# A change to a kernel

A Trainium2 kernel in Tile. Each change is traced through the code before it is run; then its result is given, and at the end why.

## The inputs

From the reference program:

~~~python
D_MODEL = 1024
BATCH = 1
SEQ = 512
DEPTH = 2
D_FF = 2816
DN_ALPHA = (2.0 * DEPTH) ** 0.25
DN_BETA = (8.0 * DEPTH) ** -0.25
LN_EPS = 1e-5
N_MOD = 9
RG_WIDTH = D_MODEL
RG_BLOCKS = 16
RG_BLOCK = RG_WIDTH // RG_BLOCKS
CONV_W = 4
RG_C = 8.0
GLA_HEADS = 4
GLA_DK = (D_MODEL // 2) // GLA_HEADS
GLA_DV = D_MODEL // GLA_HEADS
GLA_RANK = 16
GLA_TAU = 16.0
GLA_CHUNK = 64
EVEN_SPLITS = (RG_WIDTH, RG_WIDTH, GLA_HEADS * GLA_DK, GLA_HEADS * GLA_DK,
               GLA_HEADS * GLA_DV, GLA_HEADS * GLA_DV, GLA_RANK)
EVEN_OFFSETS = tuple(int(o) for o in np.cumsum(EVEN_SPLITS)[:-1])
EVEN_IN = sum(EVEN_SPLITS)
EVEN_MIX = RG_WIDTH + GLA_HEADS * GLA_DV
MLA_HEADS = 8
MLA_NOPE = 128
MLA_ROPE = 64
MLA_V = 128
MLA_Q_RANK = 256
MLA_KV_RANK = 128
MLA_QBLOCK = 128
ROPE_THETA = 10000.0
ODD_IN = MLA_Q_RANK + MLA_KV_RANK + MLA_ROPE
N_EVEN = (DEPTH + 1) // 2
N_ODD = DEPTH // 2
F32 = jnp.float32
GRID_W = 64
CTX_LEN = 256
HEAD_DIM = 64
D_CONV = 512
CONV_K = 31
def setup_inputs(seed=0):
    out = dict(first_inputs(seed))
    for name, value in second_inputs(seed + 1).items():
        if name != "x":
            out[name + "_2"] = value
    return out
def setup_inputs(seed=0):
    import zlib
    import numpy as np
    out = dict(_drawn_inputs(seed))
    spreads = {}
    factors = {'mod_b': 5.251,
     'conv_b': 7.623,
     'rg_ba': 8.0,
     'rg_bx': 8.0,
     'gla_wa2': 3.562,
     'gla_ba': 8.0,
     'gla_norm_g': 8.0,
     'q_norm_g': 8.0,
     'kv_norm_g': 8.0,
     'ctx_2': 4.102,
     'norm_g_2': 8.0,
     'b_ada_2': 5.991,
     'conv_b_2': 8.0,
     'cln_g_2': 8.0,
     'cln_b_2': 8.0,
     'na_q_norm_2': 8.0,
     'na_k_norm_2': 8.0,
     'na_rpb_2': 8.0,
     'wa_q_norm_2': 8.0,
     'wa_k_norm_2': 8.0,
     'wa_sink_2': 8.0}
    for name, (base, spread) in spreads.items():
        noise = np.random.default_rng([zlib.crc32(name.encode()), seed]).standard_normal(out[name].shape)
        drawn = base * np.exp(spread * noise) if base else spread * noise
        out[name] = jnp.asarray(drawn.astype(out[name].dtype))
    for name, factor in factors.items():
        out[name] = (out[name] * factor).astype(out[name].dtype)
    return out
~~~

## The kernel

This version passes the check below. Parts that the changes do not touch are left out, as marked.

~~~python
import math
from contextlib import ExitStack, nullcontext
import numpy as np
import concourse.bass as bass
import concourse.tile as tile
from concourse import mybir
from concourse.masks import make_identity
from concourse._compat import with_exitstack
F32 = mybir.dt.float32
F32R = mybir.dt.float32r
I32 = mybir.dt.int32
U8 = mybir.dt.uint8
# ... lines 13 to 16 left out
P = 128
D = 1024
KT = 8
S = 512
# ... lines 21 to 27 left out
class Core:
# ... lines 29 to 50 left out
    def tick(self):
        self.now += 1
        for e in [e for e in self.pipe if e[0] <= self.now]:
            try:
                e[0] = self.now + next(e[1])
            except StopIteration:
                self.pipe.remove(e)
    def push(self, gen):
        lag = next(gen)
        self.tick()
        self.pipe.append([self.now + lag, gen])
    def drain(self):
        while self.pipe:
            self.tick()
    def pop_tail(self, n=1):
        for _ in range(n):
# ... lines 67 to 71 left out
    def nm(self, s):
        self.n += 1
        return f"{s}_{self.n}"
    def pst(self):
        return self.ps.tile([P, 512], F32, tag="ps", name=self.nm("ps"))
    def bg_step(self, n=1):
        for _ in range(n):
# ... lines 79 to 84 left out
    def bg_flush(self, upto=None):
        while self.bg:
            g = self.bg.pop(0)
            for _ in g:
# ... lines 89 to 94 left out
    def split(self, src, hi, lo):
        nc = self.nc
        nc.scalar.activation(hi, src, AF.Copy)
        return nc.vector.tensor_tensor(lo, src, hi.bitcast(F32), op=ALU.subtract).ins
# ... lines 99 to 195 left out
        sl = slice(t * P, (t + 1) * P)
# ... lines 197 to 239 left out
    def tok_out(self, w, nk, act, fin, tail=4, order=None, gate=None):
        self.bg_flush()
        gate = gate()
        ps = [[self.pst(), self.pst()] for _ in range(NT)]
# ... lines 244 to 256 left out
        for k0 in range(0, nk, 2):
            bs = self.wrows(w, order[k0] * P, gate=gate)
            for i, b in enumerate(bs):
                k = k0 + i
                a = act(order[k])
                self.tick()
                if k >= nk - tail:
                    held.append((k, a, b))
# ... lines 265 to 273 left out
    def ffn(self, w_in, w_out, fin, gate):
        nc, tc = self.nc, self.tc
        with tc.tile_pool(name=self.nm("ffn"), bufs=1, reuse_waits="tile") as pool:
            self.gv = pool
            g = pool.tile([P, NFF, S], F32, name=self.nm("g"))
            for jp in range(NFF // 2):
                G = self.wcols(w_in, jp * 256)
                U = self.wcols(w_in, DFF + jp * 256)
                pss = [(self.pst(), self.pst()) for _ in range(2)]
# ... lines 283 to 303 left out
class Mixers(Core):
    def gla_head(self, gp, h, q, k, v, yb, cst, gated):
# ... lines 306 to 320 left out
        nc.vector.tensor_tensor(t2, t2, t1, op=ALU.subtract)
# ... lines 322 to 332 left out
        nc.vector.tensor_tensor(d.rearrange("p (c n) -> p c n", n=CH),
                                b3[:, :, CH - 1:CH].to_broadcast([P, 8, CH]), b3, op=ALU.subtract)
# ... lines 335 to 344 left out
        for e in range(2):
            pr = slice(e * 64, e * 64 + 64)
            nc.scalar.activation(ke[pr, e].rearrange("p t n -> p (t n)"), ps[pr, :], AF.Copy)
# ... lines 348 to 355 left out
        for t in range(NT):
            ps = self.pst()
            for n in (2 * t, 2 * t + 1):
# ... lines 359 to 367 left out
                St.append(s_)
# ... lines 369 to 382 left out
            if t % 2 == 1:
# ... lines 384 to 388 left out
                for j in range(2):
                    nc.scalar.activation(on[:, j, :], pso[:, j * 256:(j + 1) * 256], AF.Copy, scale=rs[:, j:j + 1])
# ... lines 391 to 403 left out
    def rg_pair(self, rp, jp, xps, ya, wbd, sps):
# ... lines 405 to 407 left out
        def wide(tag):
            return [rp.tile([P, S], F32, tag=tag, name=self.nm(tag), bufs=4 if tag == "xc" else 2) for _ in range(2)]
# ... lines 410 to 435 left out
    def even(self, w_in, w_out, fin, gate):
# ... lines 437 to 440 left out
        with ExitStack() as es:
            yp = es.enter_context(tc.tile_pool(name=self.nm("ev"), bufs=1, reuse_waits="tile"))
            yb = yp.tile([P, 8, S], F32, name=self.nm("yb"))
            with tc.tile_pool(name=self.nm("gla"), bufs=1, reuse_waits="tile") as gp:
# ... lines 445 to 453 left out
                for i in range(2):
                    t = gp.tile([P, NT, P], F32, name=self.nm("scT"))
                    nc.gpsimd.memset(t, 0.0)
                    scT.append(t)
                ke = gp.tile([P, 2, NT, P], F32, name=self.nm("ke"))
                nc.gpsimd.memset(ke, 0.0)
                def out_gate(h, dst):
                    gb = self.wcols(w_in, 4096 + h * 256)
                    self.bg_step()
                    for j in range(2):
# ... lines 464 to 466 left out
                        self.tick()
                for hp in range(2):
                    ubs = [self.wcols(w_in, off + hp * 256) for off in (2048, 2560)]
                    qk = [gp.tile([P, 2, S], F32, tag=f"qk{i}", name=self.nm("qk"), bufs=2) for i in range(2)]
                    pss = [(self.pst(), self.pst()) for _ in range(2)]
                    for sl in ((slice(0, 256), slice(256, 512)) if hp == 0 else (full,)):
                        for i in range(2):
                            for j in range(2):
                                self.feat(pss[i][j][:, sl], ubs[i][j], xh, xl, sl)
                                self.pop_tail()
                                self.tick()
                    self.bg_step(2)
                    for i in range(2):
                        for j in range(2):
                            nc.scalar.activation(qk[i][:, j, :], pss[i][j], AF.Copy)
# ... lines 482 to 488 left out
                    for h2 in range(2):
# ... lines 490 to 494 left out
                        for t2 in range(2):
# ... lines 496 to 504 left out
                            nc.scalar.activation(v[:, 2 * t2:2 * t2 + 2, :].rearrange("p a n -> p (a n)"), ps, AF.Copy)
                            self.tick()
# ... lines 507 to 511 left out
                for h in (2, 3):
                    sg = gp.tile([P, 2, S], F32, tag=f"qk{h - 2}", name=self.nm("sg"), bufs=2)
                    out_gate(h, sg)
                    late.append((h, sg))
# ... lines 516 to 521 left out
            with tc.tile_pool(name=self.nm("rg"), bufs=1, reuse_waits="tile") as rp:
                wbd = []
                for nm_ in ("rg_wa", "rg_wx"):
# ... lines 525 to 529 left out
                    wbd.append(t)
# ... lines 531 to 533 left out
                for jp in range(4):
# ... lines 535 to 538 left out
                    for j2 in range(2):
# ... lines 540 to 543 left out
                        nc.scalar.activation(xp[:, 3:3 + S], ps, AF.Copy)
                        xps.append(xp)
# ... lines 546 to 589 left out
class Mla(Mixers):
    def trig(self, pool, pos, freq):
# ... lines 592 to 600 left out
        for shift in (0.25, 0.0):
# ... lines 602 to 614 left out
            out.append(r)
        return out
    def rope(self, pool, dst, src, cos, sin):
# ... lines 618 to 624 left out
        nc.vector.tensor_tensor(d1, t1, t2, op=ALU.subtract)
# ... lines 626 to 628 left out
    def mla_unit(self, gp, h, t, qn, kn, qp, kp, v, oT, hold, scale):
# ... lines 630 to 632 left out
        sl = slice(t * P, n)
# ... lines 634 to 655 left out
        nc.scalar.activation(pT[:, 0:t + 1, :], ps[:, :n].rearrange("p (b n) -> p b n", n=P), AF.Copy)
# ... lines 657 to 662 left out
        if t == NT - 1:
            nc.vector.tensor_copy(oT[:, h, :], po)
    def odd(self, w_in, w_q, w_kv, w_out, fin, gate):
        nc, tc, io = self.nc, self.tc, self.io
        mm = nc.tensor.matmul
        NH = 8
# ... lines 669 to 671 left out
        with tc.tile_pool(name=self.nm("od"), bufs=1, reuse_waits="tile") as yp:
            oT = yp.tile([P, NH, S], F32, name=self.nm("oT"))
            with tc.tile_pool(name=self.nm("mla"), bufs=1, reuse_waits="tile") as gp:
# ... lines 675 to 683 left out
                for u in range(4):
                    r = self.raw(w_in[u * 256:(u + 1) * 256, :].rearrange("(a p) n -> p a n", p=P), 2, 448)
                    ws.append(self.wsplit(r, 2, 448))
# ... lines 687 to 689 left out
                kpr = [gp.tile([P, S], F32R, name=self.nm("kp")) for _ in range(2)]
                qp = (xh[:, 4:8, :], xl[:, 4:8, :])
                def z_tile(t, pz):
                    sl = slice(t * P, (t + 1) * P)
                    zt = gp.tile([P, 448], F32, tag="z", name=self.nm("z"), bufs=2)
                    nc.scalar.activation(zt, pz[:, :448], AF.Copy)
# ... lines 696 to 705 left out
                    nc.scalar.activation(zt[:, 0:256], zt[:, 0:256], AF.Copy, scale=rs[:, 0:1])
                    nc.scalar.activation(zt[:, 256:384], zt[:, 256:384], AF.Copy, scale=rs[:, 1:2])
# ... lines 708 to 713 left out
                    for b in range(3):
                        nc.scalar.activation(u[:, b, :], ps[:, b * P:(b + 1) * P], AF.Copy, scale=vo[:, b:b + 1])
# ... lines 716 to 734 left out
                for t in range(NT):
                    zs.append(z_mm(t))
# ... lines 737 to 791 left out
                def v_of(h, v, t2s=(0, 1)):
                    wh, wl = (x[:, h:h + 2, :].rearrange("p a n -> p (a n)") for x in wkv)
                    for t2 in t2s:
# ... lines 795 to 800 left out
                            mm(o, lhsT=ckl[:, 0, sl], rhs=wh, start=False, stop=True)
                        nc.scalar.activation(v[:, 2 * t2:2 * t2 + 2, :].rearrange("p a n -> p (a n)"), ps, AF.Copy)
                hold = {}
                nxt, nv = qk_new(), v_new()
                lo, hi = slice(0, 256), slice(256, 512)
                q0 = qp_mm(0)
                run_on(zs[2])
                q1 = qp_mm(1)
                qk_of(0, wqn, nxt, lo)
                v_of(0, nv, (0,))
                run_on(q0)
                run_on(zs[3])
                q2 = qp_mm(2)
                run_on(q1)
                q3 = qp_mm(3)
                qk_of(0, wqn, nxt, hi)
                v_of(0, nv, (1,))
                run_on(q2)
                run_on(q3)
                for h in range(NH):
                    (qn, kn), v = nxt, nv if h % 2 == 0 else v
                    for t in range(NT):
                        if t % 2 == 0:
                            self.bg_step()
                        self.push(self.mla_unit(gp, h, t, qn, kn, qp, kpr, v, oT, hold, scale))
                        if t == 1 and h + 1 < NH:
                            if h + 1 == 4:
                                wqn = nope(1)
                            nxt = qk_new()
                            qk_of(h + 1, wqn, nxt, slice(0, S))
                        if t == 2 and h % 2 == 1 and h + 1 < NH:
                            nv = v_new()
                            v_of(h + 1, nv)
                self.drain()
            with tc.tile_pool(name=self.nm("odo"), bufs=1, reuse_waits="tile") as op:
                def act(k):
                    h = op.tile([P, S], F32R, tag="gh", name=self.nm("gh"), bufs=5)
                    l = op.tile([P, S], F32R, tag="gl", name=self.nm("gl"), bufs=5)
                    self.split(oT[:, k, :], h, l)
                    return h, l
                self.tok_out(w_out, 8, act, fin, gate=gate)
A_LIN, A_SIG, A_GATE, NQ, NK, NV, NGATE = 0, 512, 1024, 1536, 2048, 2560, 3072
WQ, WKV, WGATE, MERGE = 3584, 4096, 4352, 4864
CTX = 256
NTOK = S + CTX
CONV_K = 31
PAD = CONV_K // 2
class Second(Mla):
    def proj_steps(self, w, c0, nblk, both, emit, ops=None):
        mm = self.nc.tensor.matmul
        xh, xl, ch, cl = ops or (self.xTh, self.xTl, self.cTh, self.cTl)
        for b0 in range(0, nblk, 2):
            ws = self.wcols(w, c0 + b0 * P)
            for j, (wh, wl) in enumerate(ws):
                px = self.pst()
                pc = self.pst()[:, :CTX] if both else None
                kt = wh.shape[1]
                for k in range(kt):
                    f, l = k == 0, k == kt - 1
                    mm(px, lhsT=wh[:, k, :], rhs=xh[:, k, :], start=f, stop=False)
                    mm(px, lhsT=wh[:, k, :], rhs=xl[:, k, :], start=False, stop=False)
                    if both:
                        mm(pc, lhsT=wh[:, k, :], rhs=ch[:, k, :], start=f, stop=False)
                        mm(pc, lhsT=wh[:, k, :], rhs=cl[:, k, :], start=False, stop=False)
                    mm(px, lhsT=wl[:, k, :], rhs=xh[:, k, :], start=False, stop=l)
                    if both:
                        mm(pc, lhsT=wl[:, k, :], rhs=ch[:, k, :], start=False, stop=l)
                    if k % 2 == 1 and not l:
                        yield
                emit(b0 + j, px, pc)
                self.bg_step(2)
                yield
    def proj_feat(self, w, c0, nblk, both, emit, ops=None):
        for _ in self.proj_steps(w, c0, nblk, both, emit, ops):
            pass
    def weave(self, units, count, filler, steps, lead=1):
        for _ in range(lead):
            next(filler, None)
        n = count + 4
        done = lead
        for i in range(n):
            u = next(units, None)
            if u is None:
                self.tick()
            else:
                self.push(u)
            while done * n < steps * (i + 1):
                next(filler, None)
                done += 1
            with self.tc.issue_after(self.pool_last):
                for _ in range(2):
                    next(self.taps, None)
        for _ in filler:
            pass
    def proj_tok(self, w, c0, lhs, emit):
        mm = self.nc.tensor.matmul
        r = self.raw(w[:, c0:c0 + 256].rearrange("(a p) n -> p a n", p=P), KT, 256)
        ws = [self.wsplit(r[:, a * 4:(a + 1) * 4, :], 4, 256) for a in range(2)]
        self.bg_step(2)
        for i0 in range(0, len(lhs), 2):
            grp = lhs[i0:i0 + 2]
            ps = self.pst()
            for i, (_, rows, fn) in enumerate(grp):
                o = ps[:rows, i * 256:(i + 1) * 256]
                for k in range(KT):
                    wh, wl = ws[k // 4][0][:, k % 4, :], ws[k // 4][1][:, k % 4, :]
                    ah, al = fn(k)
                    mm(o, lhsT=ah, rhs=wh, start=k == 0, stop=False)
                    mm(o, lhsT=ah, rhs=wl, start=False, stop=False)
                    mm(o, lhsT=al, rhs=wh, start=False, stop=k == KT - 1)
            emit([(g[0], g[1]) for g in grp], ps)
    def x_tiles(self):
        def mk(t):
            sl = slice(t * P, (t + 1) * P)
            return (t, P, lambda k: (self.xTh[:, k, sl], self.xTl[:, k, sl]))
        return [mk(t) for t in range(NT)]
    def c_tiles(self):
        def mk(t):
            sl = slice(t * P, (t + 1) * P)
            return (NT + t, P, lambda k: (self.cTh[:, k, sl], self.cTl[:, k, sl]))
        return [mk(t) for t in range(2)]
    def head_rms(self, z, parts, halves=False):
        nc = self.nc
        n = parts[0].shape[1]
        ng = n // 64
        tot = ng * len(parts)
        for i, p in enumerate(parts):
            nc.scalar.activation(z[:, i * n:(i + 1) * n], p, AF.Square)
        rs = self.sm.tile([P, 8], F32, tag="ss", name=self.nm("ss"))[:, :tot]
        nc.vector.tensor_reduce(rs, z[:, :tot * 64].rearrange("p (g n) -> p g n", n=64), axis=AX.X, op=ALU.add)
        rs = self.rstd_fast(rs, tot, EPS2, 1.0 / 64)
        for i, p in enumerate(parts):
            r = rs[:, i * ng:(i + 1) * ng]
            o = z[:, i * n:(i + 1) * n]
            if halves:
                o = o.rearrange("p (g c a n) -> p g c a n", c=2, a=2, n=16)
                p = p.rearrange("p (g a c n) -> p g a c n", a=2, c=2, n=16)
                r = r.unsqueeze(2).unsqueeze(3).to_broadcast([P, ng, 2, 16])
                for c in range(2):
                    nc.vector.tensor_tensor(o[:, :, c], p[:, :, :, c], r, op=ALU.mult)
            else:
                nc.vector.tensor_tensor(o.rearrange("p (g n) -> p g n", n=64), p.rearrange("p (g n) -> p g n", n=64),
                                        r.unsqueeze(2).to_broadcast([P, ng, 64]), op=ALU.mult)
    def softmax2(self, pool, heads, width, sinks=None):
        nc = self.nc
        c = len(heads[0]) + (sinks is not None)
        m = self.sm.tile([P, 2, 4], F32, tag="mx4", name=self.nm("mx4"))
        s = self.sm.tile([P, 2, 4], F32, tag="sm4", name=self.nm("sm4"))
        nm = self.sm.tile([P, 2], F32, tag="nmx", name=self.nm("nmx"))
        for e, parts in enumerate(heads):
            for i, p in enumerate(parts):
                nc.vector.tensor_reduce(m[:, e, i:i + 1], p, axis=AX.X, op=ALU.max)
        if sinks is not None:
# ... lines 954 to 960 left out
        for e, parts in enumerate(heads):
# ... lines 962 to 967 left out
            out.append(t[:, :o])
# ... lines 969 to 980 left out
    def stack_q(self, dst, e, src, view, scale):
        nc = self.nc
        own, oth = slice(e * 64, e * 64 + 64), slice(64 - e * 64, 128 - e * 64)
        sc = scale if isinstance(scale, float) else scale[own]
        nc.scalar.activation(view(dst[own]), src[own], AF.Copy, scale=sc)
        self.low(view(dst[oth]), src[own], sc, view(dst[own]))
    def low(self, out, src, sc, hi):
        hi = hi.bitcast(F32)
        for o, s, h in ((out, src, hi),) if len(out.shape) < 4 else [(out[:, b], src[:, b], hi[:, b]) for b in range(2)]:
            self.nc.vector.scalar_tensor_tensor(o, s, sc, h, op0=ALU.mult, op1=ALU.subtract)
    def twin(self, k, e):
        own, oth = slice(e * 64, e * 64 + 64), slice(64 - e * 64, 128 - e * 64)
        for x in k:
            self.pool_last = self.nc.gpsimd.dma_start(out=x[oth], in_=x[own]).ins
# ... lines 995 to 998 left out
    def na_unit(self, gp, b, hp, q, k, v, vc, bm, oT):
# ... lines 1000 to 1006 left out
        for e in range(2):
# ... lines 1008 to 1014 left out
            pss.append(ps)
# ... lines 1016 to 1024 left out
        for e in range(2):
            p_ = pp[e]
            pt = self.pst()
            o = 0
            for i, n in enumerate(kk):
                nc.tensor.transpose(pt[:n, i * P:(i + 1) * P], p_[:, o:o + n], self.ident)
# ... lines 1031 to 1033 left out
            while i < 4:
# ... lines 1035 to 1038 left out
                nc.scalar.activation(pT[:n, i:j + 1, :], pt[:n, i * P:(j + 1) * P].rearrange("p (a n) -> p a n", n=P), AF.Copy)
                i = j + 1
            pTs.append(pT)
# ... lines 1042 to 1048 left out
        o3 = oT[:, hp, 0:S].rearrange("p (r c) -> p c r", c=64)[:, 16 * b:16 * b + 16, :]
# ... lines 1050 to 1055 left out
    def ctx_unit(self, gp, hp, qt, lq, rk, vs, oT, sinks):
# ... lines 1057 to 1064 left out
        pt = self.pst()
        for e in range(2):
            for i in range(2):
                nc.tensor.transpose(pt[:, (2 * e + i) * P:(2 * e + i + 1) * P], pp[e][:, i * P:(i + 1) * P], self.ident)
# ... lines 1069 to 1072 left out
        nc.scalar.activation(pT.rearrange("p a n -> p (a n)"), pt, AF.Copy)
# ... lines 1074 to 1078 left out
        self.gated(oT[:, hp, qs], po[:, :P], hp)
    def na(self, w, l, both, oT):
        nc, tc = self.nc, self.tc
        with tc.tile_pool(name=self.nm("na"), bufs=1, reuse_waits="tile") as gp:
# ... lines 1083 to 1086 left out
            for g in range(2):
                qT = gp.tile([P, 2, 2, NTOK], F32R, tag="qT", name=self.nm("qT"))
                kH, kL = (gp.tile([P, 2, 2, NTOK], F32R, tag=x, name=self.nm(x)) for x in ("kH", "kL"))
                v = gp.tile([P, 7, 256], F32, tag="v", name=self.nm("v"))
                def to_T(write):
                    def emit(ids, ps):
                        self.push(gen(ids, ps))
                    def gen(ids, ps):
# ... lines 1095 to 1098 left out
                        pt = self.pst()
                        for i in range(n):
                            for b in range(2):
                                nc.tensor.transpose(pt[:, b * 256 + i * P:b * 256 + (i + 1) * P],
                                                    z[:, i * 256 + b * P:i * 256 + (b + 1) * P], self.ident)
                        t0 = ids[0][0] * P
                        src = pt.rearrange("p (b n) -> p b n", b=2)[:, :, :n * P]
# ... lines 1106 to 1115 left out
                def write_q(e, src, view):
                    self.stack_q(qT[:, :, e], e, src, view, gq)
                def write_k(e, src, view):
                    own = slice(e * 64, e * 64 + 64)
                    hi = view(kH[own, :, e])
                    nc.scalar.activation(hi, src[own], AF.Copy, scale=gk[own])
                    self.low(view(kL[own, :, e]), src[own], gk[own], hi)
                def emit_v(j, px, pc):
                    self.push(gen_v(j, px, pc))
                    if j == 0:
                        for e in range(2):
                            self.twin((kH[:, :, e], kL[:, :, e]), e)
                def gen_v(j, px, pc):
                    vx, vc = (gp.tile([P, NT, P], F32, tag="pT", name=self.nm("vT"), bufs=4).rearrange("p a n -> p (a n)")
                              for _ in range(2))
                    nc.scalar.activation(vx.rearrange("p (c r) -> p r c", r=8), px.rearrange("p (r c) -> p r c", c=64), AF.Copy)
                    nc.scalar.activation(vc[:, :CTX], pc, AF.Copy)
                    yield 1
                    for grp in (vbands[:4], vbands[4:]):
                        pt = self.pst()
                        for i, (_, c0, c1) in enumerate(grp):
                            src = vx[:, c0:c1] if c0 < S else vc[:, c0 - S:c1 - S]
                            nc.tensor.transpose(pt[:c1 - c0, i * P:(i + 1) * P], src, self.ident)
                        js = slice(j * P, (j + 1) * P)
                        t0 = grp[0][0]
                        nc.scalar.activation(v[:64, t0, js], pt[:64, 0:P], AF.Copy)
                        n = len(grp)
                        nc.scalar.activation(v[:, t0 + 1:t0 + n, js], pt[:, P:n * P].rearrange("p (a n) -> p a n", n=P), AF.Copy)
                ct, xt = self.c_tiles(), self.x_tiles()
                self.proj_tok(w, NQ + g * 256, (ct if both else []) + xt, to_T(write_q))
                self.proj_tok(w, NK + g * 256, ct + xt, to_T(write_k))
                self.proj_feat(w, NV + g * 256, 2, True, emit_v)
                def units(g=g, qT=qT, kH=kH, kL=kL, v=v):
                    for p2 in range(2):
                        hp = g * 2 + p2
                        bias = gp.tile([P, 2, 8, 32], F32, tag="bias", name=self.nm("bias"), bufs=1)
                        for e in range(2):
                            nc.gpsimd.dma_start(out=bias[:, e].rearrange("p a b -> p (a b)"),
                                                in_=self.nab[l][2 * hp + e].rearrange("a b c -> (a b) c"))
                        for b in range(4):
                            if b != 2:
                                bm = []
                                for e in range(2):
                                    t = gp.tile([P, 8, 32], F32, tag="bm", name=self.nm("bm"), bufs=4)
                                    m = masks[:, (0, 1, 1, 2)[b]].unsqueeze(1).to_broadcast([P, 8, 32])
                                    self.pool_last = nc.gpsimd.tensor_tensor(t, bias[:, e], m, op=ALU.add).ins
                                    bm.append(t)
                            yield self.na_unit(gp, b, hp, qT[:, p2], [(kH[:, p2, e], kL[:, p2, e]) for e in range(2)], v, p2 * P, bm, oT)
                        if both:
                            for qt in range(2):
                                yield self.ctx_unit(
                                    gp, hp, qt, [qT[:, p2, e] for e in range(2)], [(kH[:, p2, e], kL[:, p2, e]) for e in range(2)],
                                    [[v[:, 5 + i, p2 * P + e * 64:p2 * P + (e + 1) * 64] for i in range(2)] for e in range(2)],
                                    oT, None)
                self.weave(units(), 12 if both else 8, self.silu_gate(gp, w, NGATE, both, oT, g, 512), 8)
            self.drain()
    def wa_unit(self, gp, n, g, p2, q, k, v, sinks, oT):
        nc = self.nc
        mm = nc.tensor.matmul
        ks = list(range(max(n - 1, 0), min(n + 1, NT - 1) + 1))
        nk = len(ks)
        pas = []
        pc = self.pst()
        for e in range(2):
            pa = self.pst()
            lq = q[:, e, n * P:(n + 1) * P]
            self.score(pa[:, :nk * P], lq, k, slice(ks[0] * P, (ks[-1] + 1) * P))
            self.score(pc[:, e * CTX:(e + 1) * CTX], lq, k, slice(S, NTOK))
            pas.append(pa)
        for e in range(2):
            for i, kb in enumerate(ks):
                if kb != n:
                    sl = pas[e][:, i * P:(i + 1) * P]
                    nc.vector.tensor_tensor(sl, sl, self.wamask[:, 0 if kb < n else 1, :], op=ALU.add)
        pp = self.softmax2(gp, [[pas[e][:, :nk * P], pc[:, e * CTX:(e + 1) * CTX]] for e in range(2)], 640, sinks)
        yield 2
        pT = gp.tile([P, 5, 2, P], F32, tag="pT", name=self.nm("pT"), bufs=2)
        keys = ks + [4, 5]
        for i0 in range(0, len(keys), 2):
            m = min(2, len(keys) - i0)
            pt = self.pst()
            for i in range(m):
                for e in range(2):
                    nc.tensor.transpose(pt[:, (2 * i + e) * P:(2 * i + e + 1) * P],
                                        pp[e][:, (i0 + i) * P:(i0 + i + 1) * P], self.ident)
            nc.scalar.activation(pT[:, i0:i0 + m].rearrange("p a e n -> p (a e n)"), pt[:, :2 * m * P], AF.Copy)
        yield 1
        po = self.pst()
        for i, kt in enumerate(keys):
            for e in range(2):
                mm(po[e * 64:e * 64 + 64, :P], lhsT=v[:, kt, g * 64:(g + 1) * 64], rhs=pT[:, i, e, :],
                   start=i == 0, stop=i == len(keys) - 1)
        self.gated(oT[:, g * 2 + p2, n * P:(n + 1) * P], po[:, :P], g * 2 + p2)
    def wa(self, w, l, both, oT):
        nc, tc = self.nc, self.tc
        with tc.tile_pool(name=self.nm("wa"), bufs=1, reuse_waits="tile") as gp:
            grow = gp.tile([P, 2, 2, 32], F32, name=self.nm("wag"))
            for i, n in enumerate(("wa_q_norm_2", "wa_k_norm_2")):
                src = self.io[n][l].partition_broadcast(P).rearrange("p (a c n) -> p c a n", a=2, c=2)
                for c in range(2):
                    nc.gpsimd.dma_start(out=grow[:, i, c].rearrange("p (a n) -> p a n", a=2), in_=src[:, c])
            ac = gp.tile([P, 640], F32, tag="p", name=self.nm("axial"), bufs=4)[:, :NT * 64].rearrange("p (s t m) -> p s t m", s=2, m=32)
            nc.sync.dma_start(out=ac, in_=self.io["axial"].rearrange("p s t a n -> p s t (a n)"))
            rot = gp.tile([P, 2, 2, NT, 2, 32], F32, name=self.nm("rot"))
            for i in range(2):
                for c in range(2):
                    g0, g1 = (grow[:, i, x].unsqueeze(1).to_broadcast([P, NT, 32]) for x in (c, 1 - c))
                    nc.vector.tensor_tensor(rot[:, i, 0, :, c], ac[:, 0], g0, op=ALU.mult)
                    nc.vector.scalar_tensor_tensor(rot[:, i, 1, :, c], ac[:, 1], float(2 * c - 1), g1, op0=ALU.mult, op1=ALU.mult)
            self.wamask = gp.tile([P, 2, P], F32, name=self.nm("wamask"))
            nc.gpsimd.dma_start(out=self.wamask, in_=self.io["wa_mask"])
            ct, xt = self.c_tiles(), self.x_tiles()
            kH, kL = (gp.tile([P, 2, NTOK], F32R, name=self.nm(x)) for x in ("kH", "kL"))
            v = gp.tile([P, 6, P], F32, name=self.nm("v"))
            def roped(ids, parts, i):
                n, t0 = len(ids), ids[0][0]
                w_ = parts[0].shape[1]
                tot = w_ * len(parts)
                z = gp.tile([P, 640], F32, tag="p", name=self.nm("zn"), bufs=4)
                self.head_rms(z, parts, True)
                z4 = z[:, :tot].rearrange("p (t g m) -> p t g m", t=n, m=64)
                ng = z4.shape[2]
                r = gp.tile([P, 5, 2, P], F32, tag="pT", name=self.nm("ro"), bufs=2).rearrange("p a e n -> p (a e n)")
                r4 = r[:, :tot].rearrange("p (t g m) -> p t g m", t=n, m=64)
                if t0 >= NT:
                    g = grow[:, i].rearrange("p c m -> p (c m)").unsqueeze(1).to_broadcast([P, n * ng, 64])
                    nc.vector.tensor_tensor(r[:, :tot].rearrange("p (g m) -> p g m", m=64),
                                            z[:, :tot].rearrange("p (g m) -> p g m", m=64), g, op=ALU.mult)
                    return r
                cs, sn = (rot[:, i, x, t0:t0 + n].rearrange("p t c m -> p t (c m)").unsqueeze(2).to_broadcast([P, n, ng, 64])
# ... lines 1246 to 1252 stand in the diff
                nc.vector.tensor_tensor(r[:, :tot], r[:, :tot], t1[:, :tot], op=ALU.add)
                return r
            def emit_kv(ids, ps):
                self.push(gen_kv(ids, ps))
            def gen_kv(ids, ps):
                n = len(ids)
# ... lines 1259 to 1285 stand in the diff
                        nc.tensor.transpose(pt[:, b * 256 + i * P:b * 256 + (i + 1) * P],
                                            r[:, i * 256 + b * P:i * 256 + (b + 1) * P], self.ident)
                sl = slice(ids[0][0] * P, ids[0][0] * P + n * P)
# ... lines 1289 to 1300 stand in the diff
                        h0 = g * 4 + 2 * p2
                        sinks = self.sink[l][:, h0:h0 + 2]
                        for n in range(NT):
                            yield self.wa_unit(gp, n, g, p2, qT[:, p2], k, v, sinks, oT)
                        if both:
# ... lines 1306 to 1312 stand in the diff
        with tc.tile_pool(name=self.nm("br"), bufs=1, reuse_waits="tile") as gp:
            nt = NTOK if both else S
            oh = gp.tile([P, 4, NTOK], F32R, name=self.nm("oh"))
            ol = gp.tile([P, 4, NTOK], F32R, name=self.nm("ol"))
            for n0 in range(0, 8, 2):
                gates = []
                def emit_g(j, px, pc):
                    sg = gp.tile([P, NTOK], F32, tag="sg", name=self.nm("sg"), bufs=2)
                    nc.scalar.activation(sg[:, :S], px, AF.Sigmoid)
                    if both:
                        nc.scalar.activation(sg[:, S:], pc, AF.Sigmoid)
                    gates.append(sg)
                def emit_y(j, px, pc):
                    sg, y, last = gates[j], yT[:, n0 + j, :], None
                    for p, sl in ((px, slice(0, S)), (pc, slice(S, NTOK))):
                        if p is None:
                            continue
                        if first:
                            last = nc.vector.tensor_tensor(y[:, sl], sg[:, sl], p, op=ALU.mult).ins
                        else:
                            nc.vector.tensor_tensor(sg[:, sl], sg[:, sl], p, op=ALU.mult)
                            nc.vector.tensor_tensor(y[:, sl], y[:, sl], sg[:, sl], op=ALU.add)
                    if side is not None:
                        with tc.issue_after(last) if vector else nullcontext():
                            for _ in range(vector or 1):
                                next(side, None)
                self.proj_feat(w, gcol + n0 * P, 2, both, emit_g)
                if n0 == 0:
                    for j in range(4):
                        nc.scalar.activation(oh[:, j, :nt], oT[j][:, :nt], AF.Copy, scale=scale)
                        nc.vector.scalar_tensor_tensor(ol[:, j, :nt], oT[j][:, :nt], scale, oh[:, j, :nt].bitcast(F32),
                                                       op0=ALU.mult, op1=ALU.subtract)
                self.proj_feat(wproj, n0 * P, 2, both, emit_y,
                               ops=(oh[:, :, :S], ol[:, :, :S], oh[:, :, S:], ol[:, :, S:]))
            if side is not None:
                for _ in side:
                    pass
    def silu_gate(self, gp, w, c0, both, oT, g, width):
        nc = self.nc
        def emit(j, px, pc):
            for p, sl in ((px, slice(0, S)), (pc, slice(S, NTOK))):
                if p is None:
                    continue
                sg = gp.tile([P, width], F32, tag="p", name=self.nm("sgate"), bufs=4)[:, :p.shape[1]]
                nc.scalar.activation(sg, p, AF.Tanh, scale=0.5)
                if g == 0:
                    nc.vector.scalar_tensor_tensor(oT[:, 2 + j, sl], sg, 1.0, p, op0=ALU.add, op1=ALU.mult)
                else:
                    nc.vector.scalar_tensor_tensor(sg, sg, 1.0, p, op0=ALU.add, op1=ALU.mult)
                    nc.vector.tensor_tensor(oT[:, j, sl], oT[:, j, sl], sg, op=ALU.mult)
        return self.proj_steps(w, c0 + (1 - g) * 256, 2, both, emit)
    def conv_in(self, pool, w, l, both):
        nc = self.nc
        cw, vc = self.cw[l], self.vec2
        W = S + 2 * PAD
        WC = CTX + 2 * PAD
        blocks = []
        for j in range(4):
            a = pool.tile([P, W + WC], F32, name=self.nm("apad"))
            nc.gpsimd.memset(a, 0.0)
            blocks.append(a)
        cT = [x[:, :NTOK] for x in [pool.tile([P, NTOK], F32, name=self.nm("conv"))] + blocks[:3]]
        def emit_lin(j, px, pc):
            nc.scalar.activation(blocks[j][:, PAD:PAD + S], px, AF.Copy)
            if both:
                nc.scalar.activation(blocks[j][:, W + PAD:W + PAD + CTX], pc, AF.Copy)
        def emit_sig(j, px, pc):
            for p, o, n in ((px, PAD, S), (pc, W + PAD, CTX)):
                if p is None:
                    continue
                sg = pool.tile([P, 512], F32, tag="sg", name=self.nm("sg"), bufs=1)
                nc.scalar.activation(sg[:, :n], p, AF.Sigmoid)
                b = blocks[j][:, o:o + n]
                nc.vector.tensor_tensor(b, b, sg[:, :n], op=ALU.mult)
        wss = [self.wcols(w, c) for c in (A_LIN, A_SIG)]
        pxs = [(self.pst(), self.pst()) for _ in range(2)]
        for sl in (slice(0, 256), slice(256, 512)):
# ... lines 1390 to 1394 left out
        if both:
            self.ctx_first()
            pcs = []
            for i in range(2):
# ... lines 1399 to 1401 left out
                pcs.append([pc[:, j * 256:(j + 1) * 256] for j in range(2)])
# ... lines 1403 to 1428 left out
    def conv_ln(self, gp, l, both, cT):
# ... lines 1430 to 1432 left out
        for sl in spans:
# ... lines 1434 to 1438 left out
            nc.scalar.activation(mu, ps, AF.Copy, scale=1.0 / 512)
            sqs = []
            for j in range(4):
                nc.vector.tensor_tensor(cT[j][:, sl], cT[j][:, sl], mu, op=ALU.subtract)
                sq = gp.tile([P, S], F32, tag="sq", name=self.nm("sq"), bufs=4)[:, :n]
                nc.scalar.activation(sq, cT[j][:, sl], AF.Square)
                sqs.append(sq)
# ... lines 1446 to 1469 left out
    def rms(self, x, xn):
# ... lines 1471 to 1479 left out
        nc.scalar.activation(xn, x, AF.Copy, scale=rs)
# ... lines 1481 to 1483 left out
    def out_proj(self, w, yT, tiles, fin, gate):
# ... lines 1485 to 1499 left out
        for k0 in range(0, KT, 2):
            bs = self.wrows(w, k0 * P, gate=gate)
            for i, b in enumerate(bs):
                k = k0 + i
                a = yT(k)
                if k >= KT - tail:
                    held.append((k, a, b))
# ... lines 1507 to 1516 left out
    def second(self, l, gates, fin):
        nc, tc, io = self.nc, self.tc, self.io
        both = l == 0
# ... lines 1520 to 1522 left out
        with ExitStack() as es:
            cs, bs, ws = ExitStack(), ExitStack(), ExitStack()
            cp = cs.enter_context(pool("cv", side="right"))
# ... lines 1526 to 1533 left out
            for _ in taps_p:
# ... lines 1535 to 1547 left out
            cs.close()
# ... lines 1549 to 1558 left out
class Both(Second):
    def setups(self, dp, fp):
# ... lines 1561 to 1575 left out
        self.modb.append(m)
# ... lines 1577 to 1581 left out
        for l in range(DEPTH):
            t, g = cols(f"cw{l}", [io["conv_w_2"][l].rearrange("k (r p) -> (k r) p", p=P)])
            yield from g
            self.cw.append(t)
# ... lines 1586 to 1597 left out
        for l in range(DEPTH):
            s = c.tile([P, 8], F32, name=f"sink{l}")
            nc.gpsimd.dma_start(out=s, in_=io["wa_sink_2"][l].partition_broadcast(P))
            self.sink.append(s)
# ... lines 1602 to 1604 left out
        for l in range(DEPTH):
# ... lines 1606 to 1615 left out
            self.nab.append([full[h] for h in range(8)])
            yield
    def cols_job(self, pieces, affs):
        for w, bcol, ccs, outs in pieces:
            accs = [self.acc() for _ in ccs]
# ... lines 1621 to 1626 left out
    def rows_job(self, w, bcol, ccs, outs, scale, bias):
        cols = [self.sm.tile([P, 8], F32, tag="rowc", name=self.nm("rowc")) for _ in ccs]
# ... lines 1629 to 1644 left out
    def start(self, A, B, sc, sh):
        nc, tc, io = self.nc, self.tc, self.io
        with tc.tile_pool(name="start", bufs=1, reuse_waits="tile") as ip:
            xT = ip.tile([P, KT, S], F32, name="xT")
            units = {}
            def load(i, u):
                r = ip.tile([P, 2, D], F32, tag="mu", name=self.nm("mu"), bufs=6)
                nc.sync.dma_start(out=r, in_=io["mod_w"][0][u * 256:(u + 1) * 256, i * D:(i + 1) * D].rearrange("(a p) n -> p a n", p=P))
                units[i, u] = r
# ... lines 1654 to 1671 left out
            for i, o in ((0, sh), (1, sc)):
                acc = self.acc()
                for u in range(4):
                    if (i, u) not in units:
                        load(i, u)
                    for a in range(2):
                        self.gemv_step(units[i, u][:, a, :], 2 * u + a, [(acc, cx)])
                if i == 0:
                    for k in range(KT):
# ... lines 1681 to 1683 left out
                        nc.scalar.activation(xT[:, k, :], ps, AF.Copy)
# ... lines 1685 to 1687 left out
            for k in range(KT):
                nc.scalar.activation(self.xTh[:, k, :], xT[:, k, :], AF.Identity, bias=B[:, k:k + 1], scale=A[:, k:k + 1])
                nc.vector.tensor_scalar(xT[:, k, :], xT[:, k, :], A[:, k:k + 1], B[:, k:k + 1], op0=ALU.mult, op1=ALU.add)
                nc.vector.tensor_tensor(self.xTl[:, k, :], xT[:, k, :], self.xTh[:, k, :].bitcast(F32), op=ALU.subtract)
            for t in range(NT):
                nc.scalar.activation(self.xs[:, t, :], self.xs[:, t, :], AF.Copy, scale=ALPHA)
    def ctx_job(self, xc):
        nc, io = self.nc, self.io
        for t in range(2):
# ... lines 1697 to 1701 left out
            for h in range(2):
# ... lines 1703 to 1706 left out
                nc.scalar.activation(u, ps, AF.Copy)
# ... lines 1708 to 1719 left out
    def run(self, out):
# ... lines 1721 to 1727 left out
        with tc.tile_pool(name="first", bufs=1, reuse_waits="tile", side="right") as fp:
            self.xs = fp.tile([P, NT, D], F32, name="xs")
            gb, gr = (fp.tile([P, D], F32, name=n) for n in ("gb", "gr"))
            mods = {n: tuple(self.mod8("m") for _ in range(4)) for n in
# ... lines 1732 to 1735 left out
            self.bg.append(self.setups(dp, fp))
# ... lines 1737 to 1762 left out
            for l in range(DEPTH):
                for i in range(3):
                    last = l == DEPTH - 1 and i == 2
                    if i != 1:
                        self.bg.append(run_jobs(jobs[l, i]))
# ... lines 1768 to 1774 left out
                    def fin(t, ps, l=l, i=i, last=last, A=A, B=B, held=held):
                        x = self.resid_ln(t, ps)
                        if last:
# ... lines 1778 to 1784 left out
                            self.tailq.append(lambda: self.to_feat(xn, t, A, B))
                        else:
                            self.tailq.append(lambda: self.to_feat(x, t, A, B))
                            held.append(x)
                            if t == NT - 1:
                                self.later.append(self.affine_rows(held, io["ln_g"][l, i], io["ln_b"][l, i], ALPHA, gb))
# ... lines 1791 to 1802 left out
        for l in range(DEPTH):
            both = l == 0
            def gates(pool, l=l, both=both):
                rows = []
                for r in (6 + l, 8)[:2 if both else 1]:
                    t = pool.tile([P, D], F32, name=self.nm("grow"))
                    nc.gpsimd.dma_start(out=t, in_=gd[r].partition_broadcast(P))
                    rows.append(t)
                return rows
            def fin(pool, t, ps, both=both):
# ... lines 1813 to 1825 left out
                if t < NT:
                    self.tailq.append(lambda: self.to_feat(xn, t, *mods["x", 1][:2]))
                else:
                    self.tailq.append(lambda: self.to_feat(xn, t - NT, *mods["c", 1][:2], self.cTh, self.cTl))
# ... lines 1830 to 1885 left out
~~~

## The check

Each version is built for the chip and then run in the instruction-level simulator with its race detector on. The run must end, and the outputs must be finite and agree with the reference within bounds. A version can fail by a data race, a semaphore race, a deadlock, NaN or inf, wrong values, a read of memory that it has not written, or a refusal by the build. The simulator fills memory that was never written with NaN and refuses most reads of bytes that still belong to an earlier tile. Tile gives a tile its slot at its first write; tiles of one tag take their slots in the order in which the code first writes them, while other ready work may be reordered; a deadlock over slots is found when the kernel is built. The race detector takes semaphore waits and drains, with what follows from them, as order. Queue order serves between TensorE's matmuls and transposes, except in the row-tile case below; on another engine it does not order a compute instruction's write after an earlier compute instruction's read, whatever the distance. It also counts as data races, when nothing orders them, two engines on one PSUM bank and 32-partition quadrant, reads included; two matmuls from different row tiles of one tiling mode into one bank and quadrant; and two Pool instructions in which different Q7 cores both read or both write the same 16 partitions, the cores being counted from each operand's start partition. A wait on an engine's compute instruction covers its earlier compute instructions. Most reads of SBUF or PSUM bytes last written under another tensor's name are refused, padding included.

## Change 1, to the kernel above

~~~diff
--- before.py
+++ after.py
@@ -1246,7 +1246,7 @@
                           for x in range(2))
                 t1 = gp.tile([P, 640], F32, tag="p", name=self.nm("rp"), bufs=4)
                 t14 = t1[:, :tot].rearrange("p (t g m) -> p t g m", t=n, m=64)
-                self.pool_last = nc.gpsimd.tensor_tensor(t14, z4, cs, op=ALU.mult).ins
+                nc.vector.tensor_tensor(t14, z4, cs, op=ALU.mult)
                 for c in range(2):
                     a, b = slice(c * 32, c * 32 + 32), slice(32 - c * 32, 64 - c * 32)
                     nc.vector.tensor_tensor(r4[:, :, :, a], z4[:, :, :, b], sn[:, :, :, a], op=ALU.mult)
@@ -1259,27 +1259,24 @@
                 t0 = ids[0][0]
                 r = roped(ids, [ps[:, i * 256:i * 256 + P] for i in range(n)], 1)
                 nc.scalar.activation(v[:, t0:t0 + n, :], ps.rearrange("p (t m) -> p t m", m=256)[:, :n, P:], AF.Copy)
-                yield 1
+                yield 2
                 pt = self.pst()
                 for i in range(n):
                     nc.tensor.transpose(pt[:, i * P:(i + 1) * P], r[:, i * P:(i + 1) * P], self.ident)
                 sl = slice(ids[0][0] * P, ids[0][0] * P + n * P)
                 for e in range(2):
                     own = slice(e * 64, e * 64 + 64)
-                    nc.scalar.activation(kH[own, e, sl], pt[own, :n * P], AF.Copy)
-                    nc.vector.tensor_tensor(kL[own, e, sl], pt[own, :n * P], kH[own, e, sl].bitcast(F32), op=ALU.subtract)
-            def emit_q(qT, g):
+                    for x in (own, slice(64 - e * 64, 128 - e * 64)):
+                        nc.scalar.activation(kH[x, e, sl], pt[own, :n * P], AF.Copy)
+                        nc.vector.tensor_tensor(kL[x, e, sl], pt[own, :n * P], kH[own, e, sl].bitcast(F32), op=ALU.subtract)
+            def emit_q(qT):
                 def emit(ids, ps):
                     self.push(gen_q(ids, ps, qT))
-                    if g == 0 and not twins:
-                        twins.append(1)
-                        for e in range(2):
-                            self.twin((kH[:, e], kL[:, e]), e)
                 return emit
             def gen_q(ids, ps, qT):
                 n = len(ids)
                 r = roped(ids, [ps[:, :n * 256]], 0)
-                yield 1
+                yield 2
                 pt = self.pst()
                 for i in range(n):
                     for b in range(2):
@@ -1289,12 +1286,11 @@
                 for e in range(2):
                     self.stack_q(qT[:, :, e], e, pt.rearrange("p (b n) -> p b n", b=2)[:, :, :n * P],
                                  lambda x: x[:, :, sl], 0.125)
-            twins = []
             for g in range(2):
                 qT = gp.tile([P, 2, 2, NTOK], F32R, tag="qT", name=self.nm("qT"))
                 if g == 0:
                     self.proj_tok(w, WKV, ct + xt, emit_kv)
-                self.proj_tok(w, WQ + g * 256, (ct if both else []) + xt, emit_q(qT, g))
+                self.proj_tok(w, WQ + g * 256, (ct if both else []) + xt, emit_q(qT))
                 def units(g=g, qT=qT):
                     k = (kH[:, g], kL[:, g])
                     for p2 in range(2):
@@ -1306,7 +1302,7 @@
                             for qt in range(2):
                                 yield self.ctx_unit(gp, g * 2 + p2, qt, [qT[:, p2, e] for e in range(2)], [k] * 2,
                                                     [[v[:, 4 + i, g * 64:(g + 1) * 64] for i in range(2)]] * 2, oT, sinks)
-                self.weave(units(), 12 if both else 8, self.silu_gate(gp, w, WGATE, both, oT, g, 640), 8)
+                self.weave(units(), 12 if both else 8, self.silu_gate(gp, w, WGATE, both, oT, g, 640), 8, 2)
             self.drain()
     def branch(self, oT, scale, wproj, w, gcol, yT, both, first, side=None, vector=0):
         nc, tc = self.nc, self.tc
~~~

### Trace

**Step 1. The hunks.**
- `roped`: the product into `t14` moves from Pool to VectorE, and one update of `self.pool_last` goes. Tag `p`.
- `gen_kv`: `yield 1` becomes `yield 2`. ScalarE and VectorE now write both partition halves of `kH` and `kL`.
- `emit_q`: loses `g`, the `twins` guard and the `self.twin` DMAs.
- `gen_q`: `yield 1` becomes `yield 2`. This touches `r` (tag `pT`, bufs 2), `pt`, and when `qT` is written.
- Caller: `twins` goes, and the call becomes `emit_q(qT)`.
- `weave`: `lead` goes from 1 to 2.

**Step 2. The product on VectorE.** `nc.vector.tensor_tensor(t14, z4, cs, op=ALU.mult)` has operands [P, n, ng, 64]. All three are in SBUF and start at partition 0. `z` was written by `head_rms`, and `cs` is a slice of `rot` written during `wa` setup. The next line multiplies `z4` by `sn` in the same form on the same engine. Start quadrants are equal, so the hang that the Trainium skill's VectorE page gives for two SBUF inputs in different quadrants does not arise. The operand forms are legal.

**Step 3. The lost `pool_last`.** `weave` enters `self.tc.issue_after(self.pool_last)`. The remaining writers are `na` and `twin`. The order of `na` and `wa` within `second` is left out, as is any initial value. An older Pool instruction would only give a looser edge. No fault is visible in the printed lines.

**Step 4. The direct writes of `kH` and `kL`.** For e = 0, `own` is 0:64, and `x` takes 0:64 and then 64:128. The first trip writes `kH[0:64]` from `pt[0:64]`, then `kL[0:64]` from `pt[0:64]` and `kH[0:64]`. The second writes `kH[64:128]` from the same `pt[own]`, and `kL[64:128]` still reads `kH[own]`, already written. For e = 1 the halves swap. `stack_q` already has this cross-half form: `self.low(view(dst[oth]), src[own], ...)`. The VectorE instruction has one PSUM input and one SBUF input, both starting at the same partition. Every byte that `twin` used to copy is written, and the values agree: `kH` is the rounded value and `kL` the remainder. Removing the DMAs leaves no hole in `kH` or `kL`, provided that `gen_kv` has resumed before the first score.

**Step 5. Does `r` with two buffers deadlock under lag 2?** `push` runs the first part, ticks, and appends `now + lag`. With lag 2, r1, r2 and r3 are all written in code order before kv1's transposes. r3's first write must wait for r1's release, which needs kv1's transposes into `pt`. Those depend on r1, the identity and a PSUM slot. The PSUM tile preceding it, ps3, is read by `head_rms`, whose output z3 takes z1's slot in tag `p`. z1's readers need only r1's own slot. So r1's transposes do not depend on r3, and other ready work may pass the blocked write. No cycle shows, only lost overlap. The depth of tag `ps` is left out, though `tok_out` holds eight such tiles.

**Step 6. Are all `gen_q` writes traced before the first `wa_unit`?** Take l = 0, g = 0, `both` true, with `now` counted from 0 and the pipe empty. `proj_tok` takes its list in pairs. The K/V list `ct + xt` has six entries, so three units. The Q list is also `ct + xt`: q1 holds context tiles (columns 512:768), q2 holds x tiles 0 and 1 (columns 0:256), q3 holds x tiles 2 and 3 (256:512).

With lag 2:
- kv1: tick to 1, due 3.
- kv2: tick to 2, due 4.
- kv3: tick to 3, kv1 resumes; due 5.
- q1: tick to 4, kv2 resumes; due 6.
- q2: tick to 5, kv3 resumes; due 7.
- q3: tick to 6, q1 resumes; due 8.

After the projection, `qT` holds only columns 512:768. q2 and q3 wait in `self.pipe`.

**Step 7. Does `weave` advance the pipe first?** The lead loop is `for _ in range(lead): next(filler, None)`. The filler is `proj_steps`: two steps call `wcols`, `pst` and matmuls for k = 0 to 3, and stop at the `yield` after odd k. No `tick` stands there. The emit and its `bg_step(2)` come only after k = 7. So the larger lead adds TensorE work but moves `now` by nothing in the printed lines. The bodies of `wcols` and `bg_step` are left out; elsewhere `tick` is called separately beside them, as in `out_gate` and the `hp` loop.

Next comes `u = next(units, None)` and `self.push(u)`. In `push`, `lag = next(gen)` precedes `self.tick()`, so `wa_unit` with n = 0 runs its first part at `now` 6.

**Step 8. What that first part reads.** `lq = q[:, e, n * P:(n + 1) * P]` is columns 0:128 of `qT[:, 0]`. Its scores are traced into `pa` and `pc` at once. The only writer of those columns is q2's `stack_q` pair, which runs in the tick after this read. Dependencies follow traced order, so the matmul cannot wait for a write that comes later; instead that write is ordered after the read. `qT` is a fresh tile of this pool: q1's write gave it its slot but filled only 512:768. Columns 0:128 hold nothing written under this name.

**Step 9. The same count under lag 1.** kv1 is due at 2, kv2 at 3, kv3 at 4, q1 at 5, q2 at 6, q3 at 7. q3's push ticks to 6 and resumes q2, so columns 0:256 are written before unit 0. Unit 0's tick to 7 resumes q3, before n = 2 reads 256:384. The earlier schedule had no spare tick, and the extra lag takes away the one that it relied on.

**Step 10. The other trips.** For l = 0, g = 1, q1 resumes on q3's push and q2 is again pending at unit 0. For l = 1 the Q list is `xt` alone: q1 is due at 6 and q2 at 7, and the last push leaves `now` at 5. No column of `qT` is then written before unit 0. The keys are complete in all cases, since kv3 resumes at 5. The fault repeats, but l = 0, g = 0 meets it first.

**Step 11. Weighing.** The engine move, the cross-half key writes and the two-slot `r` close. The early read of `qT[..., 0:128]` follows from the order in `push` on every schedule; only a hidden tick in an unseen helper could rescue it. The forecast is a refused read of bytes that this tile never wrote, ahead of any NaN reaching an output.

Verdict before the run: it reads memory that it has not written, or goes out of bounds (chance of passing: 8 in 100).

### Result

The version read memory that it had not written, or went out of bounds.

~~~text
RuntimeError: Attempt to read data for sbuf tensor qT_3063_19370 (id: 2363) accessed memory that's potentially conflicting with
  - kL_2786_17949 (line 1089, id: 2164)
~~~

## Trying a fix

Steps 6 to 8 found this. The message's refused tile, qT_3063_19370, id 2363, is the `qT` read there; kL_2786_17949, id 2164, line 1089, is the earlier `kL` of `na` in those bytes. One tick after the lead, before `wa_unit` starts, supplies the missing write.

~~~diff
--- before.py
+++ after.py
@@ -1293,4 +1293,5 @@
                 self.proj_tok(w, WQ + g * 256, (ct if both else []) + xt, emit_q(qT))
                 def units(g=g, qT=qT):
+                    self.tick()
                     k = (kH[:, g], kL[:, g])
                     for p2 in range(2):
~~~

`units` starts after both lead steps. For `both`, its tick moves `now` from 6 to 7 and resumes q2; unit 0's push reaches 8 and resumes q3, before n = 2 reads 256:384. With `xt` alone the counts are 6 and 7. Both g values are covered, and lag 2 and lead 2 stay. The added risk is one `pt` while the filler holds `px` and `pc`; the left-out `ps` depth and the looser `pool_last` edge leave some doubt. Chance of passing: 87 in 100.

The patched version passed the check.

The pass confirms that one tick ahead of the first `wa_unit` is enough; it does not show that the `ps` depth leaves room to spare, and the patched version was not run on a chip. The patch cures the fault: q2's writes are now traced before the scores. It keeps both lags of 2 and the lead of 2. The tick runs once per `g`, so `na` is untouched; one in `weave` would touch it too.

## Why change 1 failed

The order that decides the case comes from the code: a read depends only on writes traced before it, and `push` runs a unit's first part ahead of its own tick. The refusal of bytes never written under this tile's name is the simulator's rule. Before the change, a lag of 1 protected these lines, since the last projection push reached the due time of the unit that writes columns 0:256 (q2 for `both`, q1 with `xt` alone). A chip would be harmed: the matmul is issued ahead of the write and would score other data (not run).

The trace in hindsight. The forecast was right, by the real cause. Steps 6 to 8 decided it, and their figures recount correctly, as do those of steps 9 and 10.

Step 5 is false in "z3 takes z1's slot in tag `p`". The first tile of that tag is `ac`, and the context unit returns before `t1`, so the order is ac, z1, z2, t1 of kv2, z3. As the fifth tile of a tag with four buffers, z3 needs a slot already released, likely that of `ac`, which is read only in the `wa` setup, not z1's. Its finding of no deadlock stands, since both the failing and the patched version were built.

Step 7 rested on the left-out bodies of `wcols` and `bg_step`; the result indicates that no hidden tick there was enough.

To carry over. When a software pipeline's `yield` lag grows, recount every due time against the ticks before the first consumer, and check whether the consumer's first part runs before or after its own push's tick.
